# A change to a kernel

A Trainium2 kernel in Tile. Each change is traced through the code before it is run; then its result is given, and at the end why.

## The inputs

From the reference program:

~~~python
D_MODEL = 1024
BATCH = 1
SEQ = 1024
DEPTH = 1
CHUNK = 64
Q_BLOCK = 128
D_MIX = D_MODEL
DIFF_HEADS = 4
DIFF_QK_DIM = 64
DIFF_V_DIM = 2 * DIFF_QK_DIM
DIFF_WIDTH = DIFF_HEADS * DIFF_V_DIM
MLA_HEADS = 4
MLA_Q_RANK = 256
MLA_KV_RANK = 128
MLA_NOPE_DIM = 128
MLA_ROPE_DIM = 64
MLA_QK_DIM = MLA_NOPE_DIM + MLA_ROPE_DIM
MLA_V_DIM = 128
MLA_WIDTH = MLA_HEADS * MLA_V_DIM
ROPE_THETA = 10000.0
REL_BUCKETS = 32
REL_MAX_DIST = 128
RMS_EPS = 1e-6
NEG_INF = -1e30
COL_DIFF_Q = DIFF_HEADS * 2 * DIFF_QK_DIM
COL_DIFF_K = DIFF_HEADS * 2 * DIFF_QK_DIM
COL_DIFF_V = DIFF_WIDTH
COL_MLA_CQ = MLA_Q_RANK
COL_MLA_CKV = MLA_KV_RANK
COL_MLA_KR = MLA_ROPE_DIM
COL_GATE = D_MIX
IN_COLS = COL_DIFF_Q + COL_DIFF_K + COL_DIFF_V + COL_MLA_CQ + COL_MLA_CKV + COL_MLA_KR + COL_GATE
kernel_name = "hybrid_diffattn_mla_parallel_heads"
_drawn_inputs = setup_inputs
def setup_inputs(seed: int = 0) -> dict:
    key = jax.random.key(seed)
    ks = jax.random.split(key, 24)
    f32 = jnp.float32
    nrm = lambda k, shape, s: jax.random.normal(k, shape, f32) * s
    gain = lambda k, shape: 1.0 + 0.1 * jax.random.normal(k, shape, f32)
    x = jax.random.normal(ks[0], (BATCH, SEQ, D_MODEL), f32)
    c = jax.random.normal(ks[1], (BATCH, D_MODEL), f32)
    offset = jax.random.randint(ks[2], (BATCH, 1), 0, 1024, dtype=jnp.int32) * CHUNK
    positions = (offset + jnp.arange(SEQ, dtype=jnp.int32)[None, :]).astype(jnp.int32)
    return {
        "x": x,
        "c": c,
        "positions": positions,
        "rel_bias": nrm(ks[3], (REL_BUCKETS, DIFF_HEADS), 0.5),
        "ada_w": nrm(ks[4], (DEPTH, D_MODEL, 3 * D_MODEL), 0.5 * D_MODEL ** -0.5),
        "ada_b": nrm(ks[5], (DEPTH, 3 * D_MODEL), 0.02),
        "norm_g": gain(ks[6], (DEPTH, D_MODEL)),
        "w_in": nrm(ks[7], (DEPTH, D_MODEL, IN_COLS), D_MODEL ** -0.5),
        "diff_q_norm": gain(ks[8], (DEPTH, DIFF_QK_DIM)),
        "diff_k_norm": gain(ks[9], (DEPTH, DIFF_QK_DIM)),
        "diff_lambda": nrm(ks[10], (DEPTH, 4, DIFF_QK_DIM), 0.1),
        "diff_sub_norm": gain(ks[11], (DEPTH, DIFF_V_DIM)),
        "mla_q_a_norm": gain(ks[12], (DEPTH, MLA_Q_RANK)),
        "mla_kv_a_norm": gain(ks[13], (DEPTH, MLA_KV_RANK)),
        "w_uq": nrm(ks[14], (DEPTH, MLA_Q_RANK, MLA_HEADS * MLA_QK_DIM), MLA_Q_RANK ** -0.5),
        "w_uk": nrm(ks[15], (DEPTH, MLA_KV_RANK, MLA_HEADS * MLA_NOPE_DIM), MLA_KV_RANK ** -0.5),
        "w_uv": nrm(ks[16], (DEPTH, MLA_KV_RANK, MLA_HEADS * MLA_V_DIM), MLA_KV_RANK ** -0.5),
        "mla_q_norm": gain(ks[17], (DEPTH, MLA_QK_DIM)),
        "mla_k_norm": gain(ks[18], (DEPTH, MLA_QK_DIM)),
        "w_out": nrm(ks[19], (DEPTH, D_MIX, D_MODEL), D_MIX ** -0.5),
    }
def setup_inputs(seed=0):
    import zlib
    import numpy as np
    out = dict(_drawn_inputs(seed))
    spreads = {}
    factors = {'rel_bias': 3.541,
     'ada_b': 5.018,
     'norm_g': 4.028,
     'diff_q_norm': 8.0,
     'diff_k_norm': 8.0,
     'diff_lambda': 8.0,
     'diff_sub_norm': 4.566,
     'mla_q_a_norm': 8.0,
     'mla_kv_a_norm': 8.0,
     'w_uq': 4.119,
     'w_uk': 4.461,
     'mla_q_norm': 8.0,
     'mla_k_norm': 8.0}
    for name, (base, spread) in spreads.items():
        noise = np.random.default_rng([zlib.crc32(name.encode()), seed]).standard_normal(out[name].shape)
        drawn = base * np.exp(spread * noise) if base else spread * noise
        out[name] = __import__('jax').numpy.asarray(drawn.astype(out[name].dtype))
    for name, factor in factors.items():
        out[name] = (out[name] * factor).astype(out[name].dtype)
    return out
~~~

## The kernel

This version passes the check below. Parts that the changes do not touch are left out, as marked.

~~~python
import math
from contextlib import ExitStack
import concourse.bass as bass
import concourse.tile as tile
from concourse import mybir
from concourse.masks import make_identity
F32 = mybir.dt.float32
F32R = mybir.dt.float32r
I32 = mybir.dt.int32
AF = mybir.ActivationFunctionType
ALU = mybir.AluOpType
AX = mybir.AxisListType
PSUM = bass.MemoryType.PSUM
DRAM = bass.MemoryType.DRAM
P = 128
S = 1024
D = 1024
NT = S // P
KT = D // P
# ... lines 20 to 29 left out
BANKS = {"a": 2, "b": 3, "c": 2, "t": 1}
GMIN = -88.0
FIRST = "acactc"
FILL = (1, 1, 1, 1, 1, 1, 1, 1, 1, 1, 0, 0)
STAGES = {"st": 2, "mst": 3}
EVAC = 300
WRAW = 5
W_LONG, W_ALL = 3, 8
PARTIAL = 2
# ... lines 39 to 43 left out
class Fused:
    def __init__(self, ctx, tc, ins, out, general, tagname, flag=None):
        self.flag = flag
        self.ctx, self.tc, self.nc = ctx, tc, tc.nc
        self.i, self.out = ins, out
        self.general = general
        self.pre = tagname
    def pool(self, ctx, name, bufs=1, **kw):
        return ctx.enter_context(self.tc.tile_pool(name=self.pre + name, bufs=bufs, **kw))
    def mm3(self, out, wh, wl, xh, xl, start, stop):
        t = self.nc.tensor
        t.matmul(out, wh, xh, start=start, stop=False)
        t.matmul(out, wh, xl, start=False, stop=False)
        t.matmul(out, wl, xh, start=False, stop=stop)
# ... lines 58 to 62 left out
        a(t, ss, AF.Ln, bias=self.eps_t, scale=scale)
# ... lines 64 to 79 left out
        self.ident, self.ones = (t.bitcast(F32) for t in (self.ident_r, self.ones_r))
# ... lines 81 to 102 left out
    def gain_products(self):
# ... lines 104 to 119 left out
        pr = t[:, 512:640].rearrange("p (a n) -> p a n", a=2)
        ls = t[:, 640:642]
        v.tensor_tensor(pr, dl[:, :, 0, :], dl[:, :, 1, :], op=ALU.mult)
        v.tensor_reduce(ls, pr, axis=AX.X, op=ALU.add)
# ... lines 124 to 126 left out
    def rope_tables(self):
# ... lines 128 to 131 left out
        parts = [t[:, h * 256 : h * 256 + 256] for t in [self.scratch(tag) for tag in ("mst", "mst", "mst", "st")] for h in range(2)]
        raw = parts.pop()
# ... lines 134 to 149 left out
        if not self.general:
            v.tensor_scalar(n, ang, 1.0 / (2.0 * math.pi), MAGIC, op0=ALU.mult, op1=ALU.add)
            v.tensor_scalar(n, n, -MAGIC, None, op0=ALU.add)
            p1 = 6.28125
# ... lines 154 to 158 left out
        else:
# ... lines 160 to 162 left out
            hi, lo, tot, f = buf(), buf(), buf(), buf()
# ... lines 164 to 197 left out
        for h in range(2):
            sl = slice(h * 32, h * 32 + 32)
            v.tensor_scalar(self.cc[:, :, sl], sh, 1.0, None, op0=ALU.add)
            v.tensor_scalar(self.sc[:, :, sl], ch, -1.0 if h == 0 else 1.0, None, op0=ALU.mult)
    def prologue(self):
# ... lines 203 to 206 left out
        self.rctx = ExitStack()
# ... lines 208 to 212 left out
        self.md_d = spill.tile([2, 4, P, S], F32, name="md_d")
# ... lines 214 to 216 left out
        self.dv_d, self.mv_d = (spill.tile([4, P, NT, P], F32, name=f"{n}v_d") for n in "dm")
# ... lines 218 to 310 left out
        def modulated(b, k, src=None):
            h32 = xp.tile([P, 512], F32, name="h32", tag="h32", bufs=3)
            sl = slice(512 * b, 512 * b + 512)
# ... lines 314 to 316 left out
            self.hTl[b].append(hp.tile([P, 512], F32R, name="hTl", tag="hl", bufs=2 * KT))
            v.scalar_tensor_tensor(self.hTl[b][k], h32, shift, self.hTh[:, k, sl].bitcast(F32), op0=ALU.add, op1=ALU.subtract)
        acc = {}
        def step(k, tiles, between={}):
            n = unit[2]
            hi, lo = unit[0][k], unit[1][k]
            for m, s in enumerate(tiles):
                if m in between:
                    between[m]()
                if k == 0:
                    tag = "aaccbbb"[s]
                    acc[s] = pt.tile([P, 512], F32, name="u1", tag=tag, bufs=BANKS[tag])
# ... lines 329 to 352 left out
        with self.tc.manual_schedule(engines={E.PE, E.DVE, E.Activation, E.Pool}):
# ... lines 354 to 415 left out
            for k in range(1, KT):
                more = k + 1 < KT
# ... lines 418 to 444 left out
    def bank(self, tag, name):
        return self.pt.tile([P, 512], F32, name=name, tag=tag, bufs=BANKS[tag])
    def fetch_rows(self, col, k, n):
        w = self.i["w_in"][0].rearrange("(k p) n -> p k n", p=P)
        raw = self.wp.tile([P, 512], F32, name="wraw", tag="wraw", bufs=WRAW)[:, :n]
# ... lines 450 to 452 left out
        pool, bufs = (self.wp, W_LONG) if self.wn % W_ALL < W_LONG else (self.w2, W_ALL - W_LONG)
        self.wn += 1
        return [pool.tile([P, 512], F32R, name=f"w{x}", tag=f"w{x}", bufs=bufs) for x in "hl"]
    def split_rows(self, unit, raw, pool):
        nc = self.nc
        hi, lo, n = unit
        h, l = (t[:, :n] for t in self.weight_pair())
        nc.scalar.copy(h, raw)
        (nc.gpsimd if pool else nc.vector).tensor_tensor(l, raw, h.bitcast(F32), op=ALU.subtract)
# ... lines 462 to 468 left out
    def unit_mm(self, acc, s, k, unit):
        hi, lo, n = unit
        sl = slice(s * P, s * P + P)
# ... lines 472 to 494 left out
    def spill(self, dst, h0, s, t, a=True, scale=None, tag="st"):
        nc = self.nc
        st = self.tmp.tile([P, 4, P], F32, name="st", tag=tag, bufs=STAGES[tag])
# ... lines 498 to 505 left out
    def evac_v(self, t, s, dst, a):
        st = self.tmp.tile([P, 512], F32, name="vst", tag="vst", bufs=2)
        if a:
            self.nc.scalar.copy(st, t)
        else:
            self.nc.vector.tensor_copy(st, t)
        self.nc.sync.dma_start(dst.rearrange("h p s n -> p h s n")[:, :, s, :], st.rearrange("p (h n) -> p h n", h=4))
    def mla_evac(self, t, s):
        lat = self.lat[s] = self.tmp.tile([P, 448], F32, name="lat", tag="lat", bufs=NT)
# ... lines 515 to 529 left out
    def mla_weights(self):
        nc, v, a, i, tmp = self.nc, self.nc.vector, self.nc.scalar, self.i, self.tmp
        def load(src, n, g, nm):
            hi = tmp.tile([P, n], F32R, name=f"{nm}h")
            lo = tmp.tile([P, n], F32R, name=f"{nm}l")
            w = n if n <= 512 else n // 2
            for c0 in range(0, n, w):
                sl = slice(c0, c0 + w)
                raw = self.wp.tile([P, 512], F32, name="wraw", tag="wraw", bufs=WRAW)[:, :w]
                nc.sync.dma_start(raw, src[:, sl])
                a.activation(hi[:, sl], raw, AF.Identity, scale=g)
                v.scalar_tensor_tensor(lo[:, sl], raw, g, hi[:, sl].bitcast(F32), op0=ALU.mult, op1=ALU.subtract)
            return hi, lo
# ... lines 543 to 554 left out
    def split(self, hi, lo, src):
        g = self.nc.gpsimd
        g.tensor_scalar(hi, src, 1.0, 0.0, op0=ALU.mult, op1=ALU.add)
        g.tensor_tensor(lo, src, hi.bitcast(F32), op=ALU.subtract)
    def mla_tile(self, s):
        nc, v, a, tmp, pt = self.nc, self.nc.vector, self.nc.scalar, self.tmp, self.pt
        lat = self.lat.pop(s)
# ... lines 562 to 574 left out
        yield
        kn = pt.tile([P, 4, P], F32, name="kn", tag="b", bufs=3)
        self.mm3(kn.rearrange("p h n -> p (h n)"), ch[:, 2], cl[:, 2], *self.wk, True, True)
# ... lines 578 to 592 left out
        vv = pt.tile([P, 512], F32, name="vv", tag="b", bufs=3)
        self.mm3(vv, ch[:, 2], cl[:, 2], *self.wv, True, True)
        self.evac_v(vv, s, self.mv_d, True)
        qn = tmp.tile([P, 4, P], F32, name="qn", tag="qn", bufs=1)
        qp = tmp.tile([P, 4, 64], F32, name="qp", tag="qp", bufs=1)
        for b in range(2):
            qq = pt.tile([P, 2, 192], F32, name="qu", tag="b", bufs=3)
            sl = slice(b * 384, b * 384 + 384)
            for k in range(2):
                wh, wl = self.wq[k]
                self.mm3(qq.rearrange("p h n -> p (h n)"), ch[:, k], cl[:, k], wh[:, sl], wl[:, sl], k == 0, k == 1)
# ... lines 604 to 609 left out
            hs = slice(2 * b, 2 * b + 2)
# ... lines 611 to 615 left out
        yield
# ... lines 617 to 621 left out
        yield
# ... lines 623 to 627 left out
    def projections(self):
# ... lines 629 to 631 left out
        tiles = [self.mla_tile(s) for s in range(NT)]
        mla = [[] for _ in range(26)]
        mla[0].append(tiles[0])
        n = 1
        for s in range(NT):
            mla[n] += [tiles[s]] + ([tiles[s - 1]] if s else [])
            mla[n + 1].append(tiles[s])
            n += 3 if s < 6 else 2
            mla[n - 1 if s < NT - 1 else n].append(tiles[min(s + 1, NT - 1)])
        late, count = [], [0]
        bias = self.bias_steps()
        next(bias, None)
        def token_unit(unit, evac, gate=None):
            for s in range(NT):
                t = self.bank("ac"[s % 2], "u")
                for k in range(KT):
                    self.unit_mm(t, s, k, unit)
                with self.tc.high_priority(offset=EVAC):
                    late.append(evac(t, s))
                if len(late) > 1:
                    fn = late.pop(0)
                    if fn is not None:
                        fn()
                for step in mla.pop(0):
                    next(step, None)
                if gate is not None:
                    next(gate, None)
                count[0] += 1
                if count[0] >= BIAS_AT:
                    next(bias, None)
        token_unit(self.dk_unit, lambda t, s: self.evac_qk(t, s, self.dk_d, True))
        gate = self.output_gate()
        token_unit(self.load_unit(COL_DQ, 512), lambda t, s: self.evac_qk(t, s, self.dq_d, False), gate)
        token_unit(self.load_unit(COL_DV, 512), lambda t, s: self.evac_v(t, s, self.dv_d, s % 2 == 0), gate)
        self.tctx.close()
        self.w2ctx.close()
    def gate_weights(self, h):
        nc = self.nc
        w = self.i["w_in"][0].rearrange("(k p) n -> p k n", p=P)
        col = COL_G + h * P
        out = []
        for b in range(2):
            raw = self.wp.tile([P, 4, P], F32, name="wraw", tag="wraw", bufs=WRAW)
            nc.sync.dma_start(raw, w[:, 4 * b : 4 * b + 4, col : col + P])
            self.wn -= self.wn % W_ALL if self.wn % W_ALL >= W_LONG else 0
            hi, lo = (t.rearrange("p (k n) -> p k n", k=4) for t in self.weight_pair())
            nc.scalar.copy(hi, raw)
            (nc.vector if b else nc.gpsimd).tensor_tensor(lo, raw, hi.bitcast(F32), op=ALU.subtract)
            out.append((hi, lo))
        return out
    def gate_tile(self, unit, h, q, tag):
        v, a = self.nc.vector, self.nc.scalar
        t = self.bank(tag, "u")
        ts = slice(q * 512, q * 512 + 512)
# ... lines 686 to 691 stand in the diff
        a.activation(st, st, AF.Ln, bias=self.ones[:, 0:1])
        a.activation(st, st, AF.Exp, scale=-1.0)
        v.tensor_tensor(st, st, t, op=ALU.mult)
        self.nc.sync.dma_start(self.sg_d[h][:, ts], st)
    def output_gate(self):
        nc, v, i = self.nc, self.nc.vector, self.i
        ada = i["ada_w"][0].rearrange("(k p) n -> p k n", p=P)
        sums = []
        for q in range(2):
            cs = slice(2 * D + q * 512, 2 * D + q * 512 + 512)
            g = self.tmp.tile([P, 512], F32, name="gsum", tag="gsum", bufs=2)
            sums.append(g)
            v.memset(g, 0.0)
            nc.gpsimd.dma_start(g[0:1, :], i["ada_b"][0:1, cs])
            for k in range(KT):
# ... lines 707 to 709 left out
                if k % 2:
                    yield
        for q, g in enumerate(sums):
            t = self.bank("t", "gps")
            nc.tensor.matmul(t, self.ones, g, start=True, stop=True)
            v.tensor_copy(g[0:1, :], t[0:1, :])
            nc.sync.dma_start(self.gate_d[:, q * 512 : q * 512 + 512], g[0:1, :])
        yield
    def bias_steps(self):
        if self.general:
            return
        nc, v, i, tmp = self.nc, self.nc.vector, self.i, self.tmp
        tile = lambda: tmp.tile([P, 512], F32, name="bias", tag="bias", bufs=BIAS_BUFS)
# ... lines 723 to 734 left out
        yield
        t = self.bank("c", "bv")
        for x in (rh, rl):
            nc.tensor.matmul(t, x, ohr, start=x is rh, stop=x is rl)
        vec = [tile()[0:4].bitcast(F32R) for _ in range(2)]
# ... lines 740 to 743 left out
        yield
        for n in range(4):
# ... lines 746 to 749 left out
            yield
            t = self.bank("c", "bt")
# ... lines 752 to 756 left out
    def load_split(self, src, hi, lo, pool=None, eng=None):
        pool, tag = (pool, "oraw") if pool else (self.m0, "raw")
        raw = pool.tile([P, 512], F32, name="raw", tag=tag, bufs=2)
        self.nc.sync.dma_start(raw, src)
        self.nc.scalar.copy(hi, raw)
        (eng or self.nc.gpsimd).tensor_tensor(lo, raw, hi.bitcast(F32), op=ALU.subtract)
    def load_v(self, pool, tag, src):
        n = src.shape[1]
        vh, vl = (pool.tile([P, n, P], F32R, name=f"v{x}", tag=tag, bufs=2) for x in "hl")
        for q in range(n // 4):
            part = lambda t: t[:, 4 * q : 4 * q + 4].rearrange("p s n -> p (s n)")
            self.load_split(part(src), part(vh), part(vl))
        return [(vh[:, j], vl[:, j]) for j in range(n)]
    def diff_operands(self, h):
        dp = self.dp
        d = self.nc.sync.dma_start
        bias = []
        if not self.general:
            b = dp.tile([P, 2, 256], F32, name="bias", tag="bias", bufs=2)
            d(b, self.bias_d[:, h].rearrange("x p n -> p x n"))
            bias = [b[:, x].bitcast(F32R) for x in range(2)]
        kT, qT = [], []
        src = self.dq_d[2 * h : 2 * h + 2].rearrange("c (x r) t -> r c x t", x=2)
        for half in range(2):
            q = dp.tile([P, 2, 2, 512], F32, name=f"dq{half}", tag="dq", bufs=2)
            for r in (0, 64):
                self.last_load = d(q[r : r + 64], src[:, :, :, half * 512 : half * 512 + 512])
            qT.append(q.bitcast(F32R))
            if half == 0:
                for c in range(2):
                    k = dp.tile([P, S], F32, name=f"dk{c}", tag="dk", bufs=4)
                    d(k, self.dk_d[2 * h + c])
                    kT.append(k.bitcast(F32R))
        return kT, qT, bias
    def mla_operands(self, h, half):
        pool = self.mp if half else self.m0
        d = self.nc.sync.dma_start
        ts = slice(half * 512, half * 512 + 512)
# ... lines 795 to 799 left out
        for r in (0, 64):
            d(qp[r : r + 64], src[:, :, ts])
        d(kp, self.mkp_d[h][:, ts])
        self.load_split(self.mk_d[h][:, ts], kh, kl, eng=self.nc.vector)
        self.load_split(self.mq_d[h][:, ts], q[:, 0], q[:, 1], eng=self.nc.vector)
        return kh, kl, kp.bitcast(F32R), q, qp.bitcast(F32R)
    def mla_values(self, h, half):
        return self.load_v(self.mp if half else self.m0, "mv", self.mv_d[h][:, 4 * half : 4 * half + 4])
    def scores(self, passes, extra, gtile, p, mx, sm, whole):
        nc = self.nc
        klen = p.shape[1]
        if not self.general and not extra:
            nc.gpsimd.memset(p[0:64, klen - 64 :], BIG)
        if self.general:
            chunks = [(0, 512), (512, 512)]
        elif klen <= 512:
            chunks = [(0, klen)]
        else:
            n = 384 if klen == 640 and whole else 512
            chunks = [(0, n), (n, klen - n)]
        for c0, n in chunks:
            lg = self.bank("b", "lg")
            w = max(n, 256)
            add = extra if c0 + n == klen else []
            ops = passes(c0, w)
            for j, (q, k) in enumerate(ops):
                self.last_mm = nc.tensor.matmul(lg[:, :w], q, k, start=j == 0, stop=j == len(ops) - 1 and not add)
            for j, m in enumerate(add):
# ... lines 828 to 833 stand in the diff
                m = n if extra or c0 + n < klen else n - 64
                nc.vector.tensor_scalar(
                    o[:, :m], lg[:, :m], 1.0, mx if c0 else None, op0=ALU.mult, op1=ALU.min, accum_out=mx
                )
                if m < n:
                    r = slice(64, P)
                    nc.vector.tensor_scalar(
                        o[r, m:], lg[r, m:n], 1.0, mx[r], op0=ALU.mult, op1=ALU.min, accum_out=mx[r]
                    )
# ... lines 843 to 848 stand in the diff
        elif c:
            t = self.dp.tile([P, S], F32, name="p1", tag="p1", bufs=2)
        else:
            t = self.dp.tile([P, (pr % 2 + 3) * 256], F32, name="p0", tag=f"p0_{pr % 2}", bufs=2)
        return t[:, :klen]
    def mla_ptile(self, pr, klen):
        if self.general:
            t = self.mp.tile([P, S], F32, name="p0", tag="p0", bufs=2)
        else:
            t = (self.mp if pr > 1 else self.m0).tile([P, (pr + 1) * 256], F32, name="p0", tag=f"p0_{pr}", bufs=2)
        return t[:, :klen]
    def general_tile(self, row, i, pool):
        if not self.general:
            return None
# ... lines 863 to 870 stand in the diff
            t = self.bank("a", "pt")
            if b == nkb // 2 - 1 and not self.general:
                order = [None, (2 * b + 1, 1), (2 * b, 0), (2 * b, 1)]
                h, l = self.last
                lo = P
                out[2 * b + 1] = (h[:, 0:256], l[:, 0:256])
                out[2 * b] = (h[:, 256:512], l[:, 256:512])
            else:
                order = [(2 * b, 0), (2 * b, 1), (2 * b + 1, 0), (2 * b + 1, 1)]
                h = self.ap.tile([P, 512], F32R, name="pTh", tag="pTh", bufs=3)
                l = self.ap.tile([P, 512], F32R, name="pTl", tag="pTl", bufs=3)
                lo = 0
                out[2 * b] = (h[:, 0:256], l[:, 0:256])
                out[2 * b + 1] = (h[:, 256:512], l[:, 256:512])
            for j, e in enumerate(order):
                if e is not None:
# ... lines 887 to 904 stand in the diff
            mx = ap.tile([P, 2], F32, name="mx", tag="mx", bufs=6)
            sm = ap.tile([P, 2], F32, name="sm", tag="sm", bufs=6)
            pp = []
            gt = self.general_tile(h, i, self.dp)
            for c in range(2):
# ... lines 910 to 926 stand in the diff
        lo = self.dp.tile([P, 256], F32R, name="sql", tag="sql", bufs=1)
        self.nc.scalar.activation(hi, o, AF.Square)
        g = self.nc.gpsimd
# ... lines 930 to 936 stand in the diff
        sg = self.dp.tile([P, 256], F32, name="sgs", tag="sgs", bufs=1)
        nc.sync.dma_start(sg, self.sg_d[h][:, sl])
        ms = self.bank("c", "ms")
        for x in (hi, lo):
            nc.tensor.matmul(ms[:, 0:256], self.ones_r, x, start=x is hi, stop=x is lo)
        ms = ms[:, 0:256]
        a.activation(ms, ms, AF.Ln, bias=self.eps_t, scale=1.0 / P)
        a.activation(ms, ms, AF.Exp, scale=-0.5)
        v.scalar_tensor_tensor(o, o, self.gsub[:, 0:1], ms, op0=ALU.mult, op1=ALU.mult)
        nc.gpsimd.tensor_tensor(sg, o, sg, op=ALU.mult)
        a.copy(hi, sg)
        hi = hi.bitcast(F32)
# ... lines 949 to 957 stand in the diff
            mx = ap.tile([P, 2], F32, name="mx", tag="mx", bufs=6)
            sm = ap.tile([P, 2], F32, name="sm", tag="sm", bufs=6)
            sl = slice(i % 4 * P, i % 4 * P + P)
            q, qp = opnd[i // 4][3:]
            def passes(c0, w):
# ... lines 963 to 978 stand in the diff
        dctx = ExitStack()
        self.m0 = self.pool(self.rctx, "mla0", side="right")
        dp = self.dp = self.pool(dctx, "diff", side="right")
        units = {0: self.gate_weights(0)}
        zf = dp.tile([P, 256], F32, name="zf", tag="sqd", bufs=2)[:, 0:P]
        v.memset(zf, 0.0)
        self.last = tuple(ap.tile([P, 512], F32R, name=f"last{x}") for x in "hl")
        for t in self.last:
            v.tensor_copy(t[:, 0:P], zf)
        opnds = {("d", 0): self.diff_operands(0)}
        vals = {"d": self.load_v(dp, "dv", self.dv_d[0])}
        gates = [(h, q) for h in range(8) for q in range(2)]
        todo = [(s, q) for q in range(2) for s in (6, 7, 4, 5, 2, 3, 0, 1)]
        outs = list(todo)
# ... lines 993 to 1006 stand in the diff
        def pair(pool, tag, n, bufs):
            return tuple(pool.tile([P, n], F32R, name=f"{tag}{x}", tag=tag, bufs=bufs) for x in "hl")
        def load_wout(j, q):
            wo[j, q] = pair(rp if q else mp, "wo", 512, 8)
            self.load_split(i["w_out"][0][j * P : j * P + P, q * 512 : q * 512 + 512], *wo[j, q], pool=mp)
        def products(acc, s, q, heads, first, last, cols=slice(0, 512)):
            sl = slice(s * P, s * P + P)
            for j in heads:
                (oh, ol), (wh, wl) = mixed[j], wo[j, q]
                self.mm3(acc[:, cols], oh[:, sl], ol[:, sl], wh[:, cols], wl[:, cols], j == first, j == last)
        def partial():
# ... lines 1018 to 1024 stand in the diff
        def add_input(s, q):
            t = self.m0.tile([P, 512], F32, name="x", tag="raw", bufs=2)
            nc.sync.dma_start(t, x[:, s, q * 512 : q * 512 + 512])
            nc.gpsimd.tensor_tensor(res[s, q], res[s, q], t, op=ALU.add)
        def finish(acc, s, q, cols=slice(0, 512)):
            sl = slice(q * 512 + cols.start, q * 512 + cols.stop)
            t = rp.tile([P, 512], F32, name="yt", tag="yt", bufs=2)[:, cols]
            r = res[s, q][:, cols]
            v.tensor_tensor(t, acc[:, cols], og[:, sl], op=ALU.mult)
            v.tensor_tensor(r, t, r, op=ALU.add)
            nc.sync.dma_start(y[:, s, sl], r)
        def split_mixed(h, sl):
            hi, lo = mixed[4 + h]
            a.copy(hi[:, sl], self.sg[h][:, sl])
            v.tensor_tensor(lo[:, sl], self.sg[h][:, sl], hi[:, sl].bitcast(F32), op=ALU.subtract)
        steps = [(k, h, pr) for k in "dm" for h in range(4) for pr in range(4)]
        steps[-4:] = steps[:-5:-1]
        if not self.general:
# ... lines 1043 to 1049 stand in the diff
                    opnds["m", 0] = [self.mla_operands(0, 0)]
                    vals["m"] = self.mla_values(0, 0)
            if n == 12:
                self.wctx.close()
                self.hctx.close()
                mp = self.mp = self.pool(self.rctx, "mla")
# ... lines 1056 to 1113 stand in the diff
                if not todo:
                    for j in range(4):
                        mixed[4 + j] = pair(rp, "mix", S, 8)
            if 28 <= n < 32:
                for s, q in outs[4 * n - 112 : 4 * n - 108]:
                    add_input(s, q)
            if n == 29:
                for j in range(3):
                    split_mixed(j, slice(0, S))
        tags = ["b", "b", "b", "t", "a", "a", "c", "c"]
        groups = [(g, q) for q in range(2) for g in ((6, 7, 4, 5), (2, 3, 0, 1))]
        for n, (g, q) in enumerate(groups):
            accs = [self.bank(tags[(4 * n + m) % 8], "o") for m in range(4)]
            if n == 0:
                for h in range(4):
                    for s, acc in zip(g, accs):
                        products(acc, s, q, [4 + h], 4, 7)
            for s, acc in zip(g, accs):
                last = n == 3 and s == g[-1]
                for cols in (slice(0, 256), slice(256, 512)) if last else (slice(0, 512),):
                    if last and cols.start:
                        acc = self.bank(tags[0], "o")
                    if n:
                        products(acc, s, q, range(4, 8), 4, 7, cols)
                    finish(acc, s, q, cols)
        self.rctx.close()
        self.pctx.close()
    def general_tiles(self):
        nc, v, i = self.nc, self.nc.vector, self.i
        dctx = self.ctx
        dp = self.pool(dctx, "gd", space=DRAM)
        self.gen_d = dp.tile([5, NT, P, S], F32, name="gen_d")
        with ExitStack() as ctx:
            tp = self.pool(ctx, "gen")
            pos = i["positions"]
            ki = tp.tile([P, S], I32, name="ki")
            nc.sync.dma_start(ki, pos.to_broadcast([P, S]))
            qi = tp.tile([P, NT], I32, name="qi")
            nc.sync.dma_start(qi, pos.rearrange("o (t p) -> p (o t)", p=P))
            rb = tp.tile([P, P], F32, name="rb")
            nc.sync.dma_start(rb, i["rel_bias"].rearrange("b h -> (b h)").unsqueeze(0).to_broadcast([P, P]))
            def limbs(src, shape, nm):
                out = []
                for j, (sh, msk) in enumerate(((12, None), (None, 4095), (6, 63))):
                    t = tp.tile(shape, I32, name=f"{nm}t", tag=f"{nm}t")
                    if sh is not None:
                        v.tensor_scalar(t, src, sh, None, op0=ALU.arith_shift_right)
                        if msk is not None:
# ... lines 1162 to 1166 left out
                    out.append(f)
                return out
            kh, kl, kc = limbs(ki, [P, S], "k")
            qh, ql, qc = limbs(qi, [P, NT], "q")
            for t in range(NT):
                dh = tp.tile([P, S], F32, name="dh", tag="dh", bufs=2)
                rel = tp.tile([P, S], F32, name="rel", tag="rel", bufs=2)
                v.tensor_scalar(dh, kh, qh[:, t : t + 1], None, op0=ALU.subtract)
                v.tensor_scalar(rel, kc, qc[:, t : t + 1], None, op0=ALU.subtract)
                mask = tp.tile([P, S], F32, name="mask", tag="mask", bufs=2)
# ... lines 1177 to 1181 left out
                n = tp.tile([P, S], F32, name="n", tag="n", bufs=2)
                v.scalar_tensor_tensor(n, rel, -1.0, rel, op0=ALU.mult, op1=ALU.max)
                bk = tp.tile([P, S], F32, name="bk", tag="bk", bufs=2)
# ... lines 1185 to 1187 left out
                for h in range(4):
                    b = tp.tile([P, S], F32, name="b", tag="b", bufs=2)
                    for k in range(32):
                        if k == 16:
                            continue
                        one = tp.tile([P, S], F32, name="one", tag="one", bufs=2)
# ... lines 1194 to 1199 left out
    def run(self):
        self.constants()
        if self.general:
# ... lines 1203 to 1206 left out
def position_flag(nc, ins, flag, tile, ps, ones):
    v = nc.vector
    used = 0
    def part(n, dtype=F32):
        nonlocal used
        used += n
        return tile[:, used - n : used].bitcast(dtype)
    posi = part(NT, I32)
    nc.gpsimd.dma_start(posi, ins["positions"].rearrange("o (t p) -> p (o t)", p=P))
    p0i = part(1, I32)
    nc.gpsimd.dma_start(p0i, ins["positions"][0:1, 0:1].to_broadcast([P, 1]))
    pos = part(NT)
    p0 = part(1)
    v.tensor_copy(pos, posi)
    v.tensor_copy(p0, p0i)
    ii = part(NT, I32)
    nc.gpsimd.iota(ii, pattern=[[P, NT]], base=0, channel_multiplier=1)
    fi = part(NT)
    v.tensor_copy(fi, ii)
    bad = part(NT + 3)
    v.tensor_scalar(pos, pos, p0[:, 0:1], None, op0=ALU.subtract)
    v.tensor_tensor(bad[:, 0:NT], pos, fi, op=ALU.not_equal)
    v.tensor_scalar(bad[:, NT : NT + 1], p0, 0.0, None, op0=ALU.is_lt)
    v.tensor_scalar(bad[:, NT + 1 : NT + 2], p0, 131072.0, None, op0=ALU.is_gt)
    q = part(1)
    r = part(1)
    v.tensor_scalar(q, p0, 1.0 / 64, None, op0=ALU.mult)
    v.tensor_scalar(r, q, MAGIC, None, op0=ALU.add)
    v.tensor_scalar(r, r, -MAGIC, None, op0=ALU.add)
    v.tensor_tensor(bad[:, NT + 2 : NT + 3], q, r, op=ALU.not_equal)
    tot = part(1)
    v.tensor_reduce(tot, bad, axis=AX.X, op=ALU.add)
    nc.tensor.matmul(ps[:, 0:1], ones, tot, start=True, stop=True)
    f = part(1)[0:1]
    v.tensor_scalar(f, ps[0:1, 0:1], 0.0, None, op0=ALU.is_gt)
    v.tensor_copy(flag, f)
def hybrid_layer(tc, ins, out, mode="both"):
    with ExitStack() as ctx:
        nc = tc.nc
        flag = ctx.enter_context(tc.tile_pool(name="flag", bufs=1)).tile([1, 1], I32, name="flag") if mode == "both" else None
        if mode in ("both", "fast"):
            with ExitStack() as c1:
                Fused(c1, tc, ins, out, False, "f_", flag).run()
        if mode == "general":
            with ExitStack() as c1:
                Fused(c1, tc, ins, out, True, "g_").run()
        if mode == "both":
            r = nc.values_load(flag[0:1, 0:1], min_val=0, max_val=1)
            with tc.If(r > 0):
                with ExitStack() as c2:
                    Fused(c2, tc, ins, out, True, "g_").run()
# ... lines 1258 to 1261 left out
def _constants():
    import numpy as np
    cst = np.zeros((P, 704), np.float32)
    for j in range(511):
        rel = j - 255
        n = abs(rel)
        b = sum(n >= t for t in THRESH) + (16 if rel > 0 else 0)
# ... lines 1269 to 1273 left out
def kernel(**inputs):
    import numpy as _np
    import concourse.bacc as _bacc
    from concourse.bass_utils import run_bass_kernel_spmd as _run
# ... lines 1278 to 1286 left out
    out = nc.dram_tensor("out_0_dram", (1, S, D), F32, kind="ExternalOutput").ap()
# ... lines 1288 to 1291 left out
~~~

## The check

Each version is built for the chip and then run in the instruction-level simulator with its race detector on. The run must end, and the outputs must be finite and agree with the reference within bounds. A version can fail by a data race, a semaphore race, a deadlock, NaN or inf, wrong values, a read of memory that it has not written, or a refusal by the build. The simulator fills memory that was never written with NaN and refuses most reads of bytes that still belong to an earlier tile. Tile gives a tile its slot at its first write; tiles of one tag take their slots in the order in which the code first writes them, while other ready work may be reordered; a deadlock over slots is found when the kernel is built.

## Change 1, to the kernel above

~~~diff
--- before.py
+++ after.py
@@ -686,6 +686,7 @@
         for k in range(KT):
             hi, lo = unit[k // 4]
             self.mm3(t, hi[:, k % 4], lo[:, k % 4], self.hTh[:, k, ts], self.hTl[q][k], k == 0, k == KT - 1)
+            yield
         st = self.wp.tile([P, 512], F32, name="sgt", tag="wraw", bufs=WRAW)
         v.tensor_scalar(st, t, GMIN, None, op0=ALU.max)
         a.activation(st, st, AF.Exp, scale=-1.0)
@@ -828,6 +829,8 @@
                 w = min(n, 256)
                 self.last_mm = nc.tensor.matmul(lg[:, n - w : n], self.ident_r, m[:, 256 - w : 256], start=False, stop=j == len(add) - 1)
             o = p[:, c0 : c0 + n]
+            if c0:
+                yield
             if self.general:
                 nc.vector.tensor_tensor(o, lg[:, :n], gtile[:, c0 : c0 + n], op=ALU.add)
             else:
@@ -843,6 +846,7 @@
         if self.general:
             nc.vector.tensor_reduce(mx, p, axis=AX.X, op=ALU.min)
         nc.scalar.activation(p, p, AF.Exp, bias=mx, scale=-1.0, accum_out=sm)
+        yield
     def ptile(self, c, pr, klen):
         if self.general:
             t = self.dp.tile([P, S], F32, name=f"p{c}", tag=f"p{c}", bufs=2 - c)
@@ -863,8 +867,12 @@
         t = pool.tile([P, S], F32, name="gt", tag="gt", bufs=1)
         self.nc.sync.dma_start(t, self.gen_d[row, i])
         return t
-    def transpose_probs(self, pr, ptiles):
+    def output(self, pr, ptiles, vals, done):
         nc = self.nc
+        acc = None
+        def products(b):
+            for j in (2 * b, 2 * b + 1):
+                self.mm3(acc, *vals[j], *out[j], j == 0, j == nkb - 1)
         nkb = NT if self.general else 2 * pr + 2
         out = {}
         for b in range(nkb // 2):
@@ -887,18 +895,18 @@
                     nc.tensor.transpose(t[:, j * P : j * P + P], ptiles[e[1]][:, e[0] * P : e[0] * P + P], self.ident)
             nc.scalar.copy(h[:, lo:512], t[:, lo:512])
             nc.vector.tensor_tensor(l[:, lo:512], t[:, lo:512], h[:, lo:512].bitcast(F32), op=ALU.subtract)
-        return out
-    def av(self, pT, vals):
-        acc = self.bank("c", "acc")
-        n = len(pT)
-        for j in range(n):
-            ph, pl = pT[j]
-            self.mm3(acc[:, 0:256], *vals[j], ph, pl, j == 0, j == n - 1)
-        return acc[:, 0:256]
-    def diff_probs(self, opnd, h, pr):
+            yield
+            if acc is None:
+                acc = self.bank("c", "acc")[:, 0:256]
+            if b:
+                products(b - 1)
+                yield
+        products(nkb // 2 - 1)
+        done(acc)
+        yield
+    def diff_probs(self, opnd, h, pr, ptiles):
         nc, v, ap = self.nc, self.nc.vector, self.ap
         kT, qT, bias = opnd
-        ptiles = []
         for j in range(2):
             i = 2 * pr + j
             klen = S if self.general else (i + 1) * P
@@ -910,17 +918,16 @@
                 q = qT[i // 4][:, c, :, (i % 4) * P : (i % 4) * P + P]
                 p = self.ptile(c, pr, klen)
                 passes = lambda c0, w: [(q[:, x], kT[c][:, c0 : c0 + w]) for x in range(2)]
-                self.scores(passes, bias, gt, p, mx[:, c : c + 1], sm[:, c : c + 1], True)
+                yield from self.scores(passes, bias, gt, p, mx[:, c : c + 1], sm[:, c : c + 1], True)
                 pp.append(p)
             v.reciprocal(sm, sm)
             v.tensor_tensor(sm[:, 1:2], sm[:, 1:2], self.nlam, op=ALU.mult)
             nc.gpsimd.tensor_scalar(pp[1], pp[1], sm[:, 1:2], 0.0, op0=ALU.mult, op1=ALU.add)
             v.scalar_tensor_tensor(pp[0], pp[0], sm[:, 0:1], pp[1], op0=ALU.mult, op1=ALU.add)
             ptiles.append(pp[0])
-        return ptiles
     def diff_out(self, vv, h, pr, ptiles):
-        pT = self.transpose_probs(pr, ptiles)
-        acc = self.av(pT, vv)
+        return self.output(pr, ptiles, vv, lambda acc: self.diff_done(acc, h, pr))
+    def diff_done(self, acc, h, pr):
         o = self.dp.tile([P, 256], F32, name="o", tag="o", bufs=3)
         self.nc.scalar.copy(o, acc)
         hi = self.dp.tile([P, 256], F32R, name="sqd", tag="sqd", bufs=2)
@@ -930,7 +937,7 @@
         sq = self.dp.tile([P, 256], F32, name="sq", tag="sq", bufs=1)
         g.tensor_tensor(sq, o, o, op=ALU.mult)
         g.tensor_tensor(lo, sq, hi.bitcast(F32), op=ALU.subtract)
-        return lambda: self.diff_norm(h, pr, o, hi, lo)
+        self.norm = lambda: self.diff_norm(h, pr, o, hi, lo)
     def diff_norm(self, h, pr, o, hi, lo):
         nc, v, a = self.nc, self.nc.vector, self.nc.scalar
         sl = slice(pr * 256, pr * 256 + 256)
@@ -949,9 +956,8 @@
         nc.gpsimd.tensor_tensor(o.bitcast(F32R), sg, hi, op=ALU.subtract)
         for x, t in enumerate((hi, o)):
             nc.sync.dma_start(self.md_d[x, h][:, sl], t)
-    def mla_probs(self, opnd, h, pr):
+    def mla_probs(self, opnd, h, pr, ptiles):
         nc, v, ap = self.nc, self.nc.vector, self.ap
-        ptiles = []
         for j in range(2):
             i = 2 * pr + j
             klen = S if self.general else (i + 1) * P
@@ -963,16 +969,14 @@
                 kh, kl, kp = (t[:, c0 % 512 : c0 % 512 + w] for t in opnd[c0 // 512][:3])
                 return [(q[:, 0, sl], kh), (q[:, 0, sl], kl), (q[:, 1, sl], kh), (qp[:, 0, sl], kp), (qp[:, 1, sl], kp)]
             p = self.mla_ptile(pr, klen)
-            self.scores(passes, [], self.general_tile(4, i, self.mp), p, mx[:, 0:1], sm[:, 0:1], False)
+            yield from self.scores(passes, [], self.general_tile(4, i, self.mp), p, mx[:, 0:1], sm[:, 0:1], False)
             v.reciprocal(sm[:, 0:1], sm[:, 0:1])
             nc.gpsimd.tensor_scalar(p, p, sm[:, 0:1], 0.0, op0=ALU.mult, op1=ALU.add)
             ptiles.append(p)
-        return ptiles
     def mla_out(self, vv, h, pr, ptiles):
-        pT = self.transpose_probs(pr, ptiles)
-        acc = self.av(pT, vv)
         sl = slice(pr * 256, pr * 256 + 256)
-        self.nc.vector.tensor_tensor(self.sg[h][:, sl], acc, self.sg[h][:, sl], op=ALU.mult)
+        gate = self.sg[h][:, sl]
+        return self.output(pr, ptiles, vv, lambda acc: self.nc.vector.tensor_tensor(gate, acc, gate, op=ALU.mult))
     def mixing(self):
         nc, v, a, i = self.nc, self.nc.vector, self.nc.scalar, self.i
         ap = self.ap = self.pool(self.rctx, "att", side="right")
@@ -993,14 +997,11 @@
         wo, mixed, res = {}, {}, {}
         x, y = (t[0].rearrange("(t p) n -> p t n", p=P) for t in (i["x"], self.out))
         self.sg = {}
-        def gate(tag="t", after=None):
+        def gate(tag="t"):
             h, q = gates.pop(0)
             if q == 0 and h < 7:
                 units[h + 1] = self.gate_weights(h + 1)
-            with ExitStack() as c:
-                if after is not None:
-                    c.enter_context(self.tc.issue_after(after.ins))
-                self.gate_tile(units[h], h, q, tag)
+            yield from self.gate_tile(units[h], h, q, tag)
         def load_sg(h):
             self.sg[h] = (rp if h else mp).tile([P, S], F32, name=f"sg{h}")
             nc.sync.dma_start(self.sg[h], self.sg_d[4 + h])
@@ -1018,7 +1019,9 @@
             if todo:
                 s, q = todo.pop(0)
                 acc = self.bank("t", "o")
-                products(acc, s, q, range(4), 0, 3)
+                for j in range(4):
+                    products(acc, s, q, [j], 0, 3)
+                    yield
                 sl = slice(q * 512, q * 512 + 512)
                 res[s, q] = rp.tile([P, 512], F32, name=f"res{s}{q}")
                 v.tensor_tensor(res[s, q], acc, og[:, sl], op=ALU.mult)
@@ -1043,7 +1046,37 @@
             steps[12:20] = [steps[n] for n in ORDER]
         last_d = max(n for n, s in enumerate(steps) if s[0] == "d")
         first_m = min(n for n, s in enumerate(steps) if s[0] == "m")
-        pending, norm = [], None
+        pending, order = [], ExitStack()
+        self.norm = None
+        def weave(*streams):
+            parts = []
+            for x, st in enumerate(streams):
+                pieces = max(st[0], 1)
+                parts += [((y + 0.5) / pieces, x) for y in range(pieces)]
+            for _, x in sorted(parts):
+                next(streams[x][1], None)
+            for st in streams:
+                for _ in st[1]:
+                    pass
+        def result(k, h, pr, p):
+            yield from (self.diff_out if k == "d" else self.mla_out)(vals[k], h, pr, p)
+            if pr == (0 if k == "m" and h == 3 else 3) and h < 3:
+                if k == "d":
+                    vals[k] = self.load_v(dp, "dv", self.dv_d[h + 1])
+                else:
+                    vals[k] = self.mla_values(h + 1, 0) + self.mla_values(h + 1, 1)
+                    load_sg(h + 1)
+            if k == "m" and h == 3:
+                split_mixed(3, slice(pr * 256, pr * 256 + 256))
+        def outputs(norm, todo):
+            if norm is not None:
+                norm()
+                yield
+            for p in todo:
+                yield from result(*p)
+        def chain(gens):
+            for g in gens:
+                yield from g
         for n in range(len(steps) + 2):
             if n == M0_LOAD:
                 with self.tc.issue_after(self.last_load.ins):
@@ -1056,58 +1089,59 @@
                 opnds["m", 0].append(self.mla_operands(0, 1))
                 vals["m"] += self.mla_values(0, 1)
                 load_sg(0)
+            streams = []
+            if n == 0:
+                for tag in FIRST:
+                    for _ in gate(tag):
+                        pass
+                if not self.general:
+                    pass
+            if n == len(steps):
+                order.close()
             if n < len(steps):
                 k, h, pr = steps[n]
                 if (k, h) not in opnds:
                     opnds[k, h] = self.diff_operands(h) if k == "d" else [self.mla_operands(h, x) for x in range(2)]
-                pending.append((k, h, pr, (self.diff_probs if k == "d" else self.mla_probs)(opnds[k, h], h, pr)))
-            if n == 0:
-                for tag in FIRST:
-                    gate(tag)
-                if self.flag is not None:
-                    position_flag(nc, i, self.flag, dp.tile([P, 512], F32, name="pos", tag="p1", bufs=2), self.bank("c", "pf"), self.ones)
+                p = []
+                pending.append((k, h, pr, p))
+                wide = 2 if self.general or pr > 1 else 1
+                streams.append((2 * wide * (2 if k == "d" else 1), (self.diff_probs if k == "d" else self.mla_probs)(opnds[k, h], h, pr, p)))
             if n == 15:
                 og = mp.tile([P, D], F32, name="gate")
                 nc.sync.dma_start(og, self.gate_d.to_broadcast([P, D]))
                 for j in range(4):
                     load_wout(j, 0)
-            if norm is not None:
-                norm()
-                norm = None
-                if n > last_d and all(p[0] == "m" for p in pending) and "r" not in vals:
-                    vals["r"] = True
-                    dctx.close()
-                    rp = self.pool(self.rctx, "res", side="right")
-                    raw = [[rp.tile([P, S], F32, name="mixd", tag="mix", bufs=8) for _ in range(2)] for _ in range(4)]
-                    for ts in (slice(768, 1024), slice(256, 768), slice(0, 256),):
-                        for j in range(4):
-                            for m in range(2):
-                                nc.sync.dma_start(raw[j][m][:, ts], self.md_d[m, j][:, ts])
+            lag = 0 if self.general or n >= len(steps) else 1 if n < first_m else 2
+            ready = [pending.pop(0) for _ in range(max(len(pending) - lag, 0))]
+            norm, self.norm = self.norm, None
+            if self.general:
+                weave(*streams)
+                streams = []
+            streams.append((sum(NT if self.general else 2 * x[2] + 2 for x in ready) + (norm is not None), outputs(norm, ready)))
+            fill, more = [], False
+            if n < 12:
+                fill = [gate() for _ in range(FILL[n])]
+            elif "r" in vals and todo:
+                fill = [partial() for _ in range(PARTIAL)]
+                more = True
+            streams.append((len(fill) * (4 if more else KT), chain(fill)))
+            weave(*streams)
+            if n == 0 and self.flag is not None:
+                position_flag(nc, i, self.flag, dp.tile([P, 512], F32, name="pos", tag="p1", bufs=2), self.bank("c", "pf"), self.ones)
+            if norm is not None and n > last_d and self.norm is None and all(p[0] == "m" for p in pending) and "r" not in vals:
+                vals["r"] = True
+                dctx.close()
+                rp = self.pool(self.rctx, "res", side="right")
+                raw = [[rp.tile([P, S], F32, name="mixd", tag="mix", bufs=8) for _ in range(2)] for _ in range(4)]
+                for ts in (slice(768, 1024), slice(256, 768), slice(0, 256),):
                     for j in range(4):
-                        mixed[j] = [t.bitcast(F32R) for t in raw[j]]
-                    for j in range(4):
-                        load_wout(j, 1)
-            lag = 0 if self.general or n >= len(steps) else 1 if n < first_m else 2
-            while len(pending) > lag:
-                k, h, pr, p = pending.pop(0)
-                if k == "d":
-                    norm = self.diff_out(vals[k], h, pr, p)
-                else:
-                    self.mla_out(vals[k], h, pr, p)
-                if pr == (0 if k == "m" and h == 3 else 3) and h < 3:
-                    if k == "d":
-                        vals[k] = self.load_v(dp, "dv", self.dv_d[h + 1])
-                    else:
-                        vals[k] = self.mla_values(h + 1, 0) + self.mla_values(h + 1, 1)
-                        load_sg(h + 1)
-                if k == "m" and h == 3:
-                    split_mixed(3, slice(pr * 256, pr * 256 + 256))
-            if n < 12:
-                for _ in range(FILL[n]):
-                    gate(after=self.last_mm)
-            elif "r" in vals and todo:
-                for _ in range(PARTIAL):
-                    partial()
+                        for m in range(2):
+                            nc.sync.dma_start(raw[j][m][:, ts], self.md_d[m, j][:, ts])
+                for j in range(4):
+                    mixed[j] = [t.bitcast(F32R) for t in raw[j]]
+                for j in range(4):
+                    load_wout(j, 1)
+            if more:
                 if len(todo) in (0, 8):
                     for j in range(4):
                         load_wout(4 + j, 0 if todo else 1)
~~~

### Trace

1. The hunks in order.
 - `gate_tile`: a `yield` after each k; bank tag "t" (or a FIRST tag).
 - `scores`: a `yield` between the second chunk's matmuls and their reading, and one at the end; tag "b".
 - `output` replaces `transpose_probs` and `av`; tags "a", "pTh"/"pTl", `self.last`, "c".
 - `diff_probs`, `mla_probs`: generators filling a passed list.
 - `diff_out`, `diff_done`, `mla_out`: the tail becomes a `done` callback, and the norm goes to `self.norm`.
 - `gate`: `issue_after` is removed.
 - `partial`: a `yield` per head.
 - Main loop: `weave`, `result`, `outputs`, `chain`. FIRST gates move before step 0's probabilities, `position_flag` moves after the weave, and the "r" block moves after the weave.

2. Does every generator run to its end? `weave` gives each stream `max(st[0], 1)` calls of `next(..., None)`, then `for _ in st[1]: pass` drains the rest. An empty `chain([])` returns None at once. At n=0 the streams are probabilities, `outputs(None, [])` and one gate. FIRST gates are drained with `for _ in gate(tag)`. Sort keys are (float, int), so no generator is ever compared. Nothing is left unemitted.

3. Is list `p` full before it is read? Lag is 1 before `first_m`, so at n=1 `ready` is step 0, whose generator was drained at n=0. At n=`first_m`, pending holds 2 and lag is 2, so `ready` is empty. At n=32 lag is 0 and `ready` is steps 30 and 31, both drained. General mode has lag 0 and reads the same step, but runs `weave(*streams)` first. Each read follows its writer.

4. `output`, pr=0: nkb=2, one trip. The order is `[None, (1,1), (0,0), (0,1)]`, lo=128, and h and l are `self.last`, whose first 128 columns were zeroed by `v.tensor_copy(t[:, 0:P], zf)`. After the yield `acc` is taken from "c", then `products(0)` does j=0 with start and j=1 with stop. For pr=3: blocks 0 to 3, with products 0, 1, 2 lagging by one and product 3 after the loop. Start is at j=0, stop at j=7, and `mm3` sets start only on its first matmul. `acc` in the closure is the enclosing variable, assigned before the first call. At most two pTh tiles are live against bufs=3. Values match the removed `av`.

5. Can interleaved accumulation groups clear each other's bits? The Trainium skill's PSUM page says a first matmul clears a whole 2 KiB bank in the quadrants it writes. The open groups at once are lg in "b", transposes in "a", acc or ms in "c", the gate or partial in "t". A tile [P, 512] F32 fills 2 KiB, one bank each, and 2+3+2+1=8. No two live groups share a bank.

6. Is there a slot cycle on "t", which has one buffer? Its users inside a weave are only the fill chain, and `chain` runs one generator to its end before the next. The gate's last reader is the `tensor_tensor(st, st, t)`, emitted before the following gate begins. On "c": `outputs` runs `norm()` first, so ms precedes acc, and ms needs only hi and lo from the previous step. On "b": the chunk held over the yield has its evacuation later in the same generator, and no other weave stream takes "b". No wait in these leads back to itself.

7. Without `issue_after`, do gate weights lock? At gate (h,0) `gate_weights(h+1)` wants two pairs where W_LONG is 3 and unit h holds 2. The second pair waits for gate (h,1) to pass k=3. That gate needs a bank ("t", or its FIRST tag) and PE, plus a "wraw" slot for `sgt`: raw b=0, raw b=1, sgt, sgt is four of five. The sequence within the tags is the former one; the removed edge only constrained PE order. All 6+10=16 gates start before n=12, where `wctx` closes.

8. Norm buffers: `lo` has one "sql" slot. The norm of step n-1 reads it at the head of `outputs` in step n, before `diff_done` of step n writes the next. `norm, self.norm = self.norm, None` takes the old one before the weave sets a new one.

9. `position_flag` takes a third "p1" tile; step 0's two are last read by the `scalar_tensor_tensor` into `pp[0]`, already emitted. Its "pf" bank in "c" follows FIRST gates with complete readers. The flag has its writer before `values_load`.

10. The "r" block. The output of `last_d` comes at last_d+2 and its norm at last_d+3. At last_d+2 the new test sees pending all "m", yet `self.norm is None` is false, so `dctx` stays open. At last_d+3 it fires, after the weave instead of before it. Does anything in that weave need `rp`? `result` calls `load_sg(h + 1)` with `rp` for head 1, when m head 0, pr 3 comes out. That is its step index plus 2, so the index must be at least last_d+2 or the name is unbound while building. `ORDER` permutes steps 12 to 19 and is left out. An order ending d, m (last_d=18, m at 19) would collide at n=21; one with last_d at 17 or below and m pr 3 at 19 would not. In general mode last_d=15 and the block fires at n=16, `load_sg(1)` at 19: clear. The printed lines do not decide the fast path.

11. Partials now start at last_d+4, two a step, 16 in all, eight steps. `split_mixed` at n=29 needs `mixed[4+j]`, made when `todo` empties at last_d+11, so last_d up to 18 serves. `add_input` at n=28 needs four entries, long done. `wo` reloads at `len(todo)` 8 and 0 follow the drained weave, so `wo[0..3, 0]` has been read.

12. In `partial`, each `products(acc, s, q, [j], 0, 3)` has start only for j=0 and stop only for j=3, so the sum is unbroken over the yields. `diff_probs` closes over `q` and `c`, but `passes` is called inside the same trip's `scores`.

13. Weighing: numbers, banks and slot order hold. For a pass the riskiest access is `load_sg(1)` through `rp` in the weave before `rp` is made; `self.norm is None` closes only the early close of `dctx`, while the late side hangs on the unprinted `ORDER`. No failure follows from printed lines, so a pass is the likelier forecast, with a build refusal as the remaining risk.

Verdict before the run: it passes the check (chance of passing: 69 in 100).

### Result

The version passed the check.

## Why change 1 passed

A near version deadlocked:

~~~text
DeadlockException: Deadlock detected!
Tile p0_7411 (needed by I-7412, InstMemset from kernel.py::813) is waiting for a slot of tag 'p0_3' of pool 'f_mla' (bufs=2); all of that tag's slots are held by p0_7239, p0_7292.
Tile lg_7464 (needed by I-7465, InstMatmult from kernel.py::827) is waiting for a slot of tag 'b' of pool 'f_ps0' (bufs=3); all of that tag's slots are held by lg_7413, lg_7420, lg_7457.
Tile o_8013 (needed by I-8062, InstMatmult from kernel.py::55) is waiting for a slot of tag 't' of pool 'f_ps0' (bufs=1); all of that tag's slots are held by o_7877.
[cut]
~~~

From that version to this one:

~~~diff
--- before.py
+++ after.py
@@ -1096,5 +1096,5 @@
                         pass
                 if not self.general:
-                    order.enter_context(self.tc.manual_schedule(engines={mybir.EngineType.PE}))
+                    pass
             if n == len(steps):
                 order.close()
~~~

The easiest place to break is the two adjacent steps that use `p0_3`. `steps[-4:] = steps[:-5:-1]` puts head 3, pr 3 (step 28) straight after head 2, pr 3 (step 27). Each takes two tiles of tag `p0_{pr}`, with `bufs=2`. With lag 2 the code writes step 28's score matmuls at n=28, but step 27's transposes, which free its two tiles, only at n=29.

The line that keeps this right is `pass`: PE has no imposed code order there, so ready transposes of step 27 can run ahead of a score matmul that waits for a bank.

The near version had `manual_schedule(engines={mybir.EngineType.PE})` on that line. Its message fits: p0_7411 waits for `p0_3`, held by p0_7239 and p0_7292 (likely step 27's pair). lg_7413 and lg_7420 are likely the two chunks of klen 896, and lg_7457 the next tile's first. None can be evacuated, so lg_7464 stops PE before the transposes. The waiting `o` tile on "t" is likely a consequence. The rule, that a slot is held until its readers are done, comes from the message and code. The build found this deadlock, so no program reached a chip.

The trace in hindsight. Right outcome, but the decisive slot wait was not examined: step 6 covered "t", "c" and "b" and stopped at the banks, so step 13's "slot order hold" had no test of `p0_3` behind it. Step 7 came nearest, with "the removed edge only constrained PE order", without asking what a fixed PE order would do. 

Steps 10, 11 and 13 rested on the left-out `ORDER`. The pass settles both doubts for this version: `rp` exists before `load_sg(1)`, and `mixed[4 + j]` exists before `split_mixed` at n=29. The recounted limits stand: index at least last_d+2 for the first, last_d at most 18 for the second.

To carry over. When streams are interleaved with a lag, check each tag whose `bufs` equals one step's tiles at adjacent steps using it: the release must be able to run before the next writer's backlog. Fixing an engine's order can remove that freedom.
